# A change to a kernel

A Trainium2 kernel in Tile for eight cores. Each change is traced through the code before it is run; then its result is given, and at the end why.

## The inputs

From the reference program:

~~~python
D_MODEL = 1024
BATCH = 1
SEQ = 512
DEPTH = 2
HEAD_DIM = 64
BLK = 128
GRID_W = 64
WIN_HEADS = 4
WIN_KV_HEADS = 2
WINDOW = 128
MLA_HEADS = 4
MLA_Q_RANK = 256
MLA_KV_RANK = 128
MLA_NOPE = 64
MLA_ROPE = 32
MLA_V = 64
AX_HEADS = 4
AX_KV_HEADS = 2
DIFF_HEADS = 4
DIFF_QK = 32
DIFF_V = 64
A_COLS = (WIN_HEADS + 2 * WIN_KV_HEADS) * HEAD_DIM
B_COLS = MLA_Q_RANK + MLA_KV_RANK + MLA_ROPE
C_COLS = (AX_HEADS + 2 * AX_KV_HEADS) * HEAD_DIM
D_COLS = DIFF_HEADS * (4 * DIFF_QK + DIFF_V)
N_IN = A_COLS + B_COLS + C_COLS + D_COLS
D_MIX = WIN_HEADS * HEAD_DIM + MLA_HEADS * MLA_V + AX_HEADS * HEAD_DIM + DIFF_HEADS * DIFF_V
D_FF = 2816
ROPE_BASE = 10000.0
NORM_EPS = 1e-5
NEG_INF = -1e30
kernel_name = "hybrid_parallel_heads_deepnorm_encoder"
_drawn_inputs = setup_float32
def setup_float32(seed: int = 0) -> dict:
    key = jax.random.key(0)
    ks = jax.random.split(key, 20)
    f32 = jnp.float32
    beta = (8 * DEPTH) ** -0.25
    def nrm(k, shape, scale):
        return jax.random.normal(k, shape, f32) * scale
    return {
        "x": nrm(ks[0], (BATCH, SEQ, D_MODEL), 1.0),
        "w_in": nrm(ks[1], (DEPTH, D_MODEL, N_IN), D_MODEL ** -0.5),
        "win_sink": nrm(ks[2], (DEPTH, WIN_HEADS), 0.5),
        "mla_q_norm": 1.0 + nrm(ks[3], (DEPTH, MLA_Q_RANK), 0.02),
        "mla_w_uq": nrm(ks[4], (DEPTH, MLA_Q_RANK, MLA_HEADS * (MLA_NOPE + MLA_ROPE)), MLA_Q_RANK ** -0.5),
        "mla_kv_norm": 1.0 + nrm(ks[5], (DEPTH, MLA_KV_RANK), 0.02),
        "mla_w_ukv": nrm(ks[6], (DEPTH, MLA_KV_RANK, MLA_HEADS * (MLA_NOPE + MLA_V)), MLA_KV_RANK ** -0.5),
        "ax_q_norm": 1.0 + nrm(ks[7], (DEPTH, HEAD_DIM), 0.02),
        "ax_k_norm": 1.0 + nrm(ks[8], (DEPTH, HEAD_DIM), 0.02),
        "diff_lambda": nrm(ks[9], (DEPTH, 4, DIFF_QK), 0.1),
        "diff_subln": 1.0 + nrm(ks[10], (DEPTH, DIFF_V), 0.02),
        "w_out": nrm(ks[11], (DEPTH, D_MIX, D_MODEL), beta * D_MIX ** -0.5),
        "ffn_w_gu": nrm(ks[12], (DEPTH, 2, D_MODEL, 2 * D_FF), D_MODEL ** -0.5),
        "ffn_w_down": nrm(ks[13], (DEPTH, 2, D_FF, D_MODEL), beta * D_FF ** -0.5),
        "ln_g": 1.0 + nrm(ks[14], (DEPTH, 3, D_MODEL), 0.02),
        "ln_b": nrm(ks[15], (DEPTH, 3, D_MODEL), 0.02),
    }
def setup_float32(seed=0):
    import zlib
    import numpy as np
    out = dict(_drawn_inputs(seed))
    spreads = {}
    factors = {'win_sink': 8.0,
     'mla_q_norm': 8.0,
     'mla_kv_norm': 8.0,
     'ax_q_norm': 8.0,
     'ax_k_norm': 8.0,
     'diff_lambda': 4.214,
     'diff_subln': 8.0}
    for name, (base, spread) in spreads.items():
        noise = np.random.default_rng([zlib.crc32(name.encode()), seed]).standard_normal(out[name].shape)
        drawn = base * np.exp(spread * noise) if base else spread * noise
        out[name] = __import__('jax').numpy.asarray(drawn.astype(out[name].dtype))
    for name, factor in factors.items():
        out[name] = (out[name] * factor).astype(out[name].dtype)
    return out
def setup_inputs():
    return {k: jnp.asarray(v).astype(jnp.bfloat16) for k, v in setup_float32(0).items()}
~~~

## The kernel

This version passes the check below. Parts that the changes do not touch are left out, as marked.

~~~python
import math
import ml_dtypes
import numpy as np
import concourse.bass as bass
from concourse import mybir
F32 = mybir.dt.float32
F16 = mybir.dt.float16
BF16 = mybir.dt.bfloat16
ACT = mybir.ActivationFunctionType
OP = mybir.AluOpType
AX = mybir.AxisListType
NCORE = 8
GROUPS = [list(range(NCORE))]
S = 512
D = 1024
DFF = 2816
FF = DFF // NCORE
OWN = S // NCORE
NCH = 2
CT = OWN // NCH
CN = CT * NCORE
KT = D // 128
EPS = 1e-5
# ... lines 24 to 34 left out
def _host_tables():
# ... lines 36 to 39 left out
    dist_d = (-dist).astype(np.float16)
    dist_a = np.where(dist <= 128, -dist, -1e30).astype(ml_dtypes.bfloat16)
# ... lines 42 to 45 left out
    cc, sc = _angles(pos % 64, 32)
    ac = np.concatenate([cr, cr, cc, cc], 1)
    as_ = np.concatenate([-sr, sr, -sc, sc], 1)
    rope = np.zeros((NCORE, 128, 4, OWN), np.float32)
    for r in range(NCORE):
        sl = slice(r * OWN, (r + 1) * OWN)
        rope[r, :, 0] = np.tile(mc[sl].T, (4, 1))
        rope[r, :, 1] = np.tile(ms[sl].T, (4, 1))
        rope[r, :, 2] = np.tile(ac[sl].T, (2, 1))
        rope[r, :, 3] = np.tile(as_[sl].T, (2, 1))
    rope = rope.reshape(NCORE * 128, 4 * OWN)
# ... lines 57 to 66 left out
    c16 = np.zeros((128, 3 + 4, 128), np.float32)
    c16[:, 0:3] = f[:, 0:3]
    for c in range(2):
        half = i64[:, 32 * c:32 * c + 32]
# ... lines 71 to 73 left out
    cb = np.zeros((128, 9, 128), np.float32)
# ... lines 75 to 84 left out
    cb[0, 8] = 1.0
    sel = np.zeros((128, 4, 2, 96), np.float32)
# ... lines 87 to 92 left out
class Kern:
    def __init__(self, tc, ins, outs, es):
        self.tc, self.nc, self.ins, self.out = tc, tc.nc, ins, outs[0]
        nc = self.nc
        self.const = es(tc.sbuf_pool(name="const", bufs=1))
# ... lines 98 to 102 left out
    def pbig(self):
        return self.big.tile([128, 512], F32, name="pb", tag="pb")
# ... lines 105 to 108 left out
        if self.flip:
            self.nc.vector.tensor_copy(out, in_)
        else:
            self.nc.scalar.copy(out, in_)
    def exchange(self, dst, src, **kw):
# ... lines 114 to 162 stand in the diff
        nc.vector.tensor_copy(vb[:], pv[:])
        vt = self.const.tile([128, 128], F32, name="vt")
        nc.vector.tensor_copy(vt[:], vb[:])
        self.vt = vt
        pr = self.psmall()
        nc.tensor.matmul(pr[:, 0:4], self.cb[:, 5, :], vb[:, 102:106], start=True, stop=True)
        vr = self.const.tile([128, 4], F32, name="vr")
        nc.vector.tensor_copy(vr[:], pr[:, 0:4])
        self.axt = []
        for l in range(2):
            a = self.const.tile([128, 4, OWN], F32, name=f"axt{l}")
            for j in range(2):
# ... lines 175 to 182 stand in the diff
        bc = self.const.tile([128, 264], F32, name="bc")
        nc.vector.tensor_copy(bc[:], pb[:, 0:264])
        sink = self.const.tile([128, 2], F32, name="sink")
        bs = bc[:, 0:8].rearrange("p (l h) -> p l h", l=2)
        for h in range(4):
            nc.vector.tensor_copy(sink[h * 32:(h + 1) * 32], bs[h * 32:(h + 1) * 32, :, h])
        nsink = self.const.tile([128, 2], F32, name="nsink")
        nc.vector.tensor_scalar(nsink[:], sink[:], -1.0, None, OP.mult)
# ... lines 191 to 195 left out
        nc.vector.tensor_reduce(out=ls[:], in_=pr_[:], axis=AX.X, op=OP.add)
        le = self.const.tile([128, 2, 2], F32, name="lamexp")
        nc.scalar.activation(le[:], ls[:], ACT.Exp)
        lamv = self.const.tile([128, 2], F32, name="lamv")
        sub = self.const.tile([128, 2], F32, name="sublng")
        nc.vector.tensor_tensor(lamv[:], le[:, :, 1], le[:, :, 0], OP.subtract)
        self.lam_init = [0.8 - 0.6 * math.exp(-0.3 * l) for l in range(2)]
        for l in range(2):
            nc.vector.tensor_scalar(lamv[:, l:l + 1], lamv[:, l:l + 1], -self.lam_init[l], None, OP.add)
            nc.vector.tensor_scalar(sub[:, l:l + 1], vt[:, 106 + l:107 + l], 1.0 - self.lam_init[l], None, OP.mult)
# ... lines 206 to 228 stand in the diff
        src = ins["ffn_w_gu"][l, i].rearrange("(k p) n -> p k n", p=128)
        q = self.queue
        for s in range(2):
            for k in (0, 4):
                q.append(lambda s=s, k=k: nc.sync.dma_start(
                    out=gu[:, k:k + 4, s, :], in_=src[:, k:k + 4, bass.ds(self.pid * FF + s * DFF, FF)]))
        dn = self.wp.tile([128, 3, D], BF16, name=f"dn{l}{i}", tag=f"dn{i}")
        wd = ins["ffn_w_down"][l, i]
        q.append(lambda: nc.sync.dma_start(out=dn[:, 0:2, :], in_=wd[0:256, :].rearrange("(k p) n -> p k n", p=128)))
        q.append(lambda: nc.sync.dma_start(out=dn[0:96, 2, :], in_=wd[256:352, :]))
        return gu, dn
    def load_in(self, l):
        nc, ins = self.nc, self.ins
# ... lines 242 to 248 left out
        src = ins["w_in"][l].rearrange("(k p) n -> p k n", p=128)
# ... lines 250 to 252 left out
    def load_out(self, l):
        nc, ins = self.nc, self.ins
# ... lines 255 to 265 left out
    def prep_small(self, l, w):
        nc = self.nc
        uqr = self.wp.tile([128, 2, 4, 128], BF16, name=f"uqr{l}", tag="uqr")
        sv = w["uq"][:].rearrange("p k (h c) -> p k h c", c=96)
# ... lines 270 to 283 left out
        for hp in range(2):
            pt = self.small.tile([128, 128], BF16, name="pt", tag="ps")
            nc.tensor.transpose(pt[:], uk[:, hp, :], self.ident_b)
            nc.vector.tensor_copy(ukt[:, hp, :], pt[:])
        w["ukt"], w["uv"] = ukt, uv
    def prep_rot(self, l, w):
        nc = self.nc
# ... lines 291 to 304 stand in the diff
        self.xn = self.const.tile([64, D], BF16, name="xn")
        nc.sync.dma_start(out=self.xn[:], in_=self.ins["x"][0])
    def start_x2(self):
        nc = self.nc
# ... lines 309 to 315 stand in the diff
            nc.vector.tensor_copy(xs[c][:], pt[:, :, c * CT:(c + 1) * CT])
        nc.vector.tensor_copy(self.X[:], pt[:])
        return xs
    def new_xs(self, c):
        return self.act.tile([128, KT, CT], F16, name="xs", tag=f"xs{c}", bufs=1)
    def gather_x(self, c, xs):
        xg = self.act.tile([128, NCORE, KT * CT], F16, name="xg", tag=f"xg{c}", bufs=1)
        self.exchange(xg[:], xs[:].rearrange("p k t -> p (k t)"), repeat="R p f -> S p R f")
        return xg
    def new_x(self):
        return self.act.tile([128, KT, OWN], F32, name="X", tag="X")
    def gu(self, xg, W, h, m):
# ... lines 328 to 335 left out
        sl = self.act.tile([128, CN], F32, name="sl", tag="sl")
# ... lines 337 to 360 left out
    def ln_begin(self, y, c):
        nc, T = self.nc, CT
        cs = slice(c * CT, (c + 1) * CT)
# ... lines 364 to 369 left out
    def ln_stats(self, st):
        nc, T = self.nc, CT
        z, sb = st
        ps = self.psmall()
        for k in range(KT):
            nc.tensor.matmul(ps[:, 0:2 * T], self.cb[:, 1, :], sb[:, :, k, :], start=(k == 0), stop=(k == KT - 1))
        return z, ps
    def ln_fin(self, st, c, l, i, Xn, out16, xl=None):
        nc, T = self.nc, CT
        z, ps = st
        cs = slice(c * CT, (c + 1) * CT)
        sv = self.act.tile([128, 3, T], F32, name="st", tag="st")
        bt = lambda a: a.unsqueeze(1).to_broadcast([128, KT, T])
        li = (l * 3 + i) * KT
        bg = lambda o: self.vt[:, o + li:o + li + KT].unsqueeze(2).to_broadcast([128, KT, T])
        nc.scalar.activation(sv[:, 0, :], ps[:, 0:T], ACT.Square)
        zc = self.act.tile([128, KT, T], F32, name="zc", tag="zc")
        nc.vector.tensor_tensor(zc[:], z[:], bt(ps[:, 0:T]), OP.subtract)
        nc.vector.tensor_tensor(sv[:, 1, :], ps[:, T:2 * T], sv[:, 0, :], OP.subtract)
        self.rsqrt(sv[:, 2, :], sv[:, 1, :])
        nc.vector.tensor_tensor(zc[:], zc[:], bg(0), OP.mult)
        nc.vector.tensor_tensor(zc[:], zc[:], bt(sv[:, 2, :]), OP.mult)
        nc.vector.tensor_tensor(out16, zc[:], bg(48), OP.add)
        if Xn is not None:
            nc.vector.tensor_tensor(Xn[:, :, cs], zc[:], bg(48), OP.add)
        if xl is not None:
            nc.vector.tensor_tensor(xl, Xn[:, :, cs], out16, OP.subtract)
# ... lines 397 to 399 left out
    def ffn_phase(self, l, i, xg, pumps, mid=None):
        nc = self.nc
        W = self.W[l, i]
        h = [self.act.tile([128, 3, CN], F16, name="h", tag="h") for _ in range(2)]
        ys = [self.act.tile([128, NCORE, KT, CT], F16, name="ys", tag="ys") for _ in range(2)]
        pm = iter(pumps)
        for m in range(3):
            self.pump(next(pm), self.gu(xg[0], W, h[0], m))
        self.pump(next(pm), self.gu(xg[1], W, h[1], 0))
        self.down(W, h[0], ys[0], range(4))
        rv0 = self.scatter(ys[0])
        if mid is not None:
            mid()
# ... lines 413 to 435 stand in the diff
            i = 0
            o = slot * T + c * CT
            for part in ((xh, xl) if lo else (xh,)):
                for k in range(KT):
# ... lines 440 to 466 stand in the diff
        VS = m1.tile([64, 512], F16, name="VS")
# ... lines 468 to 483 stand in the diff
        rk = m1.tile([128, 2, T], F32, name="rk")
        self.rsqrt(rk[:].rearrange("p a t -> p (a t)"), ps[:, 0:2 * T])
        ck = m1.tile([128, T], F32, name="ck")
        kr = m1.tile([32, 3, T], F32, name="kr")
        nc.vector.tensor_tensor(kr[:, 0, :], pB[0:32, T:2 * T], self.rope[0:32, 0, :], OP.mult)
        nc.vector.tensor_tensor(kr[:, 1, :], pB[0:32, 2 * T:3 * T], self.rope[0:32, 1, :], OP.mult)
# ... lines 490 to 497 stand in the diff
        nc.scalar.copy(KS2[0:32, 3, :], kr[:, 2, :])
        nc.scalar.copy(KS2[32:64, 3, :], kr[:, 2, :])
        nc.vector.tensor_tensor(KS2[:, 0, :], cc[:, 0, :], rk[:, 1, :], OP.mult)
        nc.vector.tensor_tensor(KS2[:, 2, :], ck[:], KS2[:, 1, :], OP.subtract)
        krl = m1.tile([32, T], F16, name="krl")
        nc.vector.tensor_tensor(krl[:], kr[:, 2, :], KS2[0:32, 3, :], OP.subtract)
        nc.vector.tensor_copy(KS2[64:96, 3, :], krl[:])
        KA2 = m1.tile([128, NCORE, 4 * T], F16, name="KA2")
# ... lines 506 to 512 stand in the diff
            self.W[1, 0] = self.load_ffn(1, 0)
        QN, QA, QC, QD = self.QN, self.QA, self.QC, self.QD
        ev = lambda a: a.rearrange("p (c q) -> p c q", c=2)
        n = 0
# ... lines 517 to 523 stand in the diff
                    nc.vector.tensor_scalar(QA[ps_, :, g, i, :], src, 0.125, None, OP.mult)
                n += 1
        scD = 32.0 ** -0.5
# ... lines 527 to 546 stand in the diff
        pm = iter((2, 2, 2, 1, 1, 1, 1, 1, 1, 1))
        def scores(mms):
            s = self.pbig()
            for n, (lt, rh) in enumerate(mms):
                nc.tensor.matmul(s[:], lt, rh, start=(n == 0), stop=(n == len(mms) - 1))
            return s
        def softmax(s, sink=False):
            nm = self.act.tile([128, 4], F32, name="nm", tag="nm", bufs=4)
            nc.vector.tensor_reduce(out=nm[:, 0:1], in_=s[:], axis=AX.X, op=OP.max, negate=True)
            if sink:
                nc.vector.tensor_tensor(nm[:, 0:1], nm[:, 0:1], self.nsink[:, l:l + 1], OP.min)
            p = self.act.tile([128, 512], F16, name="p", tag="p", bufs=4)
            ex = nc.scalar.activation(p[:], s[:], ACT.Exp, bias=nm[:, 0:1], accum_out=nm[:, 1:2])
# ... lines 560 to 568 stand in the diff
            return dg
        def S(kind, c, t=0):
            fl = lambda a: a.rearrange("p a b q -> p (a b q)")
            if kind == "A":
                s = scores([(fl(QA[:, c]), kv1[:, 0]), (self.cb[0:64, 6 + c, :], self.tab_a[:])])
            elif kind == "D":
                s = scores([(fl(QD[:, t, c]), kv1[:, 1 + t]), (self.c16[0:64, 3 + 2 * c + t, :], self.tab_d[:])])
            elif kind == "C":
                s = scores([(fl(QC[:, c]), kv2[:, 0])])
            else:
                fb = lambda a: a.rearrange("p h q -> p (h q)")
# ... lines 580 to 586 stand in the diff
            else:
                dg = diag(rl)
            B[kind, c, t] = (p, dg)
        def P(kind, c, e):
            pt = self.pbig()
            if kind == "D":
                for t in range(2):
                    p, dg = B[kind, c, t]
                    for j in range(4):
                        o = t * 256 + j * 64
                        nc.tensor.matmul(pt[:, o:o + 64], p[:, j * 128:(j + 1) * 128], dg[:], start=True, stop=True)
            else:
                p, dg = B[kind, c, 0]
                for j in range(4):
                    nc.tensor.matmul(pt[:, j * 128:(j + 1) * 128], p[:, j * 128:(j + 1) * 128], dg[:], start=True, stop=True)
            PT = self.act.tile([128, 512], F16, name="PT", tag="PT", bufs=3)
            self.evac_on(e, PT[:], pt[:])
            B[kind, c, "PT"] = PT
        def O(kind, c):
            PT = B[kind, c, "PT"]
            o = self.psmall()
            cs = C[c]
            if kind in "AC":
# ... lines 610 to 612 left out
                for g in range(2):
                    ps_ = slice(64 * g, 64 * g + 64)
# ... lines 615 to 624 left out
            for i in range(2):
                ps_ = slice(64 * i, 64 * i + 64)
                dst = OD[ps_, :, cs] if kind == "D" else OT[ps_, 2:4, cs]
                self.evac_on(i, dst, ov[ps_, :, i, :])
            if kind == "D":
                sqd = m1.tile([128, 2, CT], BF16, name="sqd", tag=f"sqd{c}")
                nc.scalar.activation(sqd[:], OD[:, :, cs], ACT.Square)
                B["sqd", c] = sqd
        def subln(c):
            ps = self.psmall()
            nc.tensor.matmul(ps[:, 0:2 * CT], self.cb[:, 4, :], B["sqd", c][:], start=True, stop=True)
# ... lines 636 to 642 stand in the diff
            nc.tensor.matmul(ps[:, T:3 * T], self.cf[:, 2, :], sqq[:, 2:4, :], start=True, stop=True)
            rq = m1.tile([128, 3, T], F32, name="rq")
# ... lines 645 to 651 stand in the diff
                for part in range(2):
                    for k in range(2):
                        nc.tensor.matmul(sl(pU, slot), w["uqr"][:, k, slot, :], cqs[:, part, k, :], start=(n == 0), stop=(n == 3))
                        n += 1
            scB = 96.0 ** -0.5
            qn = m1.tile([128, 2, T], F32, name="qn")
            nc.vector.scalar_tensor_tensor(qn[:], sl(pU, 0, 2).rearrange("p (a t) -> p a t", a=2), scB,
                                           rq[:, 0:1, :].to_broadcast([128, 2, T]), OP.mult, OP.mult)
            for i in range(2):
                ps_ = slice(64 * i, 64 * i + 64)
# ... lines 662 to 672 left out
        def q_absorb():
            pA = self.pbig()
            for hp in range(2):
                for part in range(2):
                    nc.tensor.matmul(pA[:, hp * 128:(hp + 1) * 128], w["ukt"][:, hp, :],
                                     QN[:, part, hp, :, :], start=(part == 0), stop=(part == 1))
            pr = self.psmall()
            for h in range(4):
                for part in range(2):
                    nc.tensor.matmul(pr[0:96, h * T:(h + 1) * T], self.sel[:, h, part, :], B["qrs"][:, part, :],
                                     start=(part == 0), stop=(part == 1))
            QB = m1.tile([128, 2, 2, 4, CT], F16, name="QB")
            qv = pA[:, 0:256].rearrange("p (h c q) -> p c h q", h=4, c=2)
            nc.scalar.copy(QB[:, 0], qv)
            nc.vector.tensor_tensor(QB[:, 1], qv, QB[:, 0], OP.subtract)
            QBr = m1.tile([96, 2, 4, CT], F16, name="QBr")
            nc.scalar.copy(QBr[:], pr[0:96, 0:256].rearrange("p (h c q) -> p c h q", h=4, c=2))
            B["QB"], B["QBr"] = QB, QBr
        def q_axial():
            rq = B["rq"]
# ... lines 693 to 700 stand in the diff
                for i in range(2):
                    pi = slice(64 * i, 64 * i + 64)
                    nc.vector.tensor_tensor(QC[ps_, :, g, i, :], ev(c1[pi, g, :]), ev(rq[pi, 1 + g, :]), OP.mult)
        def v_b():
            VB = m1.tile([128, 4, 256], F16, name="VB")
            CH = m1.tile([128, 4, NCORE, 16], F16, name="CH")
            nc.vector.tensor_copy(CH[:], kv2[:, 1])
            for jj in range(2):
                pv = self.pbig()
                for j in range(2):
                    nc.tensor.matmul(pv[:, j * 256:(j + 1) * 256], CH[:, 2 * jj + j].rearrange("p r e -> p (r e)"), w["uv"][:], start=True, stop=True)
                self.evac_on(jj, VB[:, 2 * jj:2 * jj + 2, :].rearrange("p a b -> p (a b)"), pv[:])
            B["VB"] = VB
        def wout(c):
            po = self.psmall()
            for m in range(KT):
                for k in range(8):
# ... lines 718 to 762 stand in the diff
        self.X = Xn
        return [xg0, xg1]
    def store(self, c, xb):
        nc = self.nc
        on = self.act.tile([CT, D], BF16, name="on", tag=f"on{c}", bufs=1)
        pt = self.big.tile([CT, D], BF16, name="pto", tag="pb")
        for k in range(KT):
            nc.tensor.transpose(pt[:, k * 128:(k + 1) * 128], xb[:, k, :], self.ident_b)
        for e in range(2):
            self.evac_on(e, on[:, e * 512:(e + 1) * 512], pt[:, e * 512:(e + 1) * 512])
        og = self.act.tile([128, 2, D], BF16, name="og", tag=f"xg{c}", bufs=1)
        self.exchange(og[:], on[:], repeat="R (j p) f -> S (R p) j f", sizes={"j": 2, "p": 16})
        o = self.out[0].rearrange("(r c j p) n -> c r p j n", r=NCORE, c=NCH, j=2)
        for r in range(NCORE):
            (nc.sync if r % 2 else nc.scalar).dma_start(out=o[c, r], in_=og[r * 16:(r + 1) * 16])
    def run(self, es):
        nc = self.nc
        self.queue = []
# ... lines 781 to 790 stand in the diff
        self.QA = self.const.tile([128, 2, 2, 2, CT], F16, name="QA")
        self.QC = self.const.tile([128, 2, 2, 2, CT], F16, name="QC")
        self.QD = self.const.tile([128, 2, 2, 2, 2, CT], F16, name="QD")
        self.KS2 = self.const.tile([128, 4, OWN], F16, name="KS2")
        nc.vector.memset(self.KS2[96:128, 3, :], 0.0)
        for t in (self.QN, self.QA, self.QC, self.QD):
# ... lines 797 to 815 stand in the diff
                self.ln_fin(st, 0, l, 2, Xn, xs[0][:])
                xg0 = self.gather_x(0, xs[0])
                st = self.ln_stats(self.red(rv1, 1))
                self.ln_fin(st, 1, l, 2, Xn, xs[1][:])
                xg = [xg0, self.gather_x(1, xs[1])]
                self.X = Xn
            else:
                xb = [self.act.tile([128, KT, CT], BF16, name="xb", tag="xb") for _ in range(2)]
                self.ln_fin(st, 0, l, 2, None, xb[0][:])
                st = self.red(rv1, 1)
                self.store(0, xb[0])
                st = self.ln_stats(st)
# ... lines 828 to 834 left out
~~~

## The check

Each version is built for the chip and then run in the instruction-level simulator with its race detector on. The run must end, and the outputs must be finite and agree with the reference within bounds. A version can fail by a data race, a semaphore race, a deadlock, NaN or inf, wrong values, a read of memory that it has not written, or a refusal by the build. The simulator fills memory that was never written with NaN and refuses most reads of bytes that still belong to an earlier tile. Tile gives a tile its slot at its first write; tiles of one tag take their slots in the order in which the code first writes them, while other ready work may be reordered; a deadlock over slots is found when the kernel is built.

## Change 1, to the kernel above

~~~diff
--- before.py
+++ after.py
@@ -114,49 +114,54 @@
         with self.tc.collective(replica_groups=GROUPS, shared_outs=[dst], sems=1) as cc:
             inc = cc.remote_dma_broadcast_einops(dst, src, remote_sem=cc.sems[0], **kw)
             cc.wait_inc(cc.sems[0], inc, acquire=[dst])
-    def constants(self):
+    def constants_a(self):
+        nc = self.nc
+        self.tabs = _host_tables()
+        self.idb = self.const.tile([128, 128], BF16, name="idb")
+        t = nc.inline_tensor(np.ascontiguousarray(self.tabs[5][:, 0:128]), name="tab_id")
+        nc.scalar.dma_start(out=self.idb[:], in_=t[:, :])
+        self.ident_b = self.idb
+    def constants_b(self):
         nc, ins = self.nc, self.ins
-        dist_a, dist_d, rope, sel, c16, cb = _host_tables()
-        pid = nc.scalar.partition_id()
+        dist_a, dist_d, rope, sel, c16, cb = self.tabs
+        pid = self.pid
+        q = self.queue
+        def load(dst, src):
+            q.append(lambda: nc.sync.dma_start(out=dst, in_=src))
+        self.cb = self.const.tile([128, 9, 128], BF16, name="cb")
         self.c16 = self.const.tile([128, 7, 128], F16, name="c16")
-        self.cb = self.const.tile([128, 9, 128], BF16, name="cb")
-        t = nc.inline_tensor(cb, name="tab_cb")
-        nc.scalar.dma_start(out=self.cb[:].rearrange("p a b -> p (a b)"), in_=t[:, :])
-        t = nc.inline_tensor(c16, name="tab_c16")
-        nc.scalar.dma_start(out=self.c16[:].rearrange("p a b -> p (a b)"), in_=t[:, :])
         self.tab_a = self.const.tile([64, 512], BF16, name="tab_a")
         self.tab_d = self.const.tile([64, 512], F16, name="tab_d")
         self.rope = self.const.tile([128, 4, OWN], F32, name="rope")
-        t = nc.inline_tensor(rope, name="tab_rope")
-        nc.scalar.dma_start(out=self.rope[:].rearrange("p a b -> p (a b)"), in_=t[bass.ds(pid * 128, 128), :])
-        t = nc.inline_tensor(dist_a, name="tab_da")
-        nc.scalar.dma_start(out=self.tab_a[:], in_=t[bass.ds(pid * OWN, OWN), :])
-        t = nc.inline_tensor(dist_d, name="tab_dd")
-        nc.scalar.dma_start(out=self.tab_d[:], in_=t[bass.ds(pid * OWN, OWN), :])
         self.sel = self.const.tile([128, 4, 2, 96], F16, name="sel")
-        t = nc.inline_tensor(sel, name="tab_sel")
-        nc.scalar.dma_start(out=self.sel[:].rearrange("p a b c -> p (a b c)"), in_=t[:, :])
+        self.vec = vec = self.const.tile([128, 128], BF16, name="vec")
+        self.row = row = self.const.tile([1, 264], BF16, name="row")
+        nc.gpsimd.memset(vec[:], 0.0)
+        load(self.cb[:].rearrange("p a b -> p (a b)"), nc.inline_tensor(cb, name="tab_cb")[:, :])
+        load(self.c16[:].rearrange("p a b -> p (a b)"), nc.inline_tensor(c16, name="tab_c16")[:, :])
+        load(vec[0:48, :], ins["ln_g"].rearrange("l i (k p) -> (l i k) p", p=128))
+        load(vec[48:96, :], ins["ln_b"].rearrange("l i (k p) -> (l i k) p", p=128))
+        load(vec[96:100, :], ins["mla_q_norm"].rearrange("l (k p) -> (l k) p", p=128))
+        load(vec[100:102, :], ins["mla_kv_norm"][:, :])
+        for r0, name in ((102, "ax_q_norm"), (104, "ax_k_norm"), (106, "diff_subln")):
+            load(vec[r0:r0 + 2, :].rearrange("a (b d) -> a b d", b=2),
+                 ins[name][:, :].unsqueeze(1).to_broadcast([2, 2, 64]))
+        load(row[:, 0:8], ins["win_sink"].rearrange("l h -> (l h)").unsqueeze(0))
+        load(row[:, 8:264], ins["diff_lambda"].rearrange("l a d -> (l a d)").unsqueeze(0))
+        load(self.rope[:].rearrange("p a b -> p (a b)"), nc.inline_tensor(rope, name="tab_rope")[bass.ds(pid * 128, 128), :])
+        load(self.tab_a[:], nc.inline_tensor(dist_a, name="tab_da")[bass.ds(pid * OWN, OWN), :])
+        load(self.tab_d[:], nc.inline_tensor(dist_d, name="tab_dd")[bass.ds(pid * OWN, OWN), :])
+        load(self.sel[:].rearrange("p a b c -> p (a b c)"), nc.inline_tensor(sel, name="tab_sel")[:, :])
         self.ident = self.c16[:, 0, :]
         self.ident_half = self.c16[:, 1, :]
         self.stack = self.c16[:, 2, 0:64]
-        self.ident_b = self.cb[:, 0, :]
+        self.epsb = self.const.tile([128, 1], F32, name="epsb")
+        nc.vector.memset(self.epsb[:], EPS)
+    def constants_c(self):
+        nc, ins = self.nc, self.ins
+        vec, row = self.vec, self.row
         self.cf = self.const.tile([128, 3, 128], F32, name="cf")
         nc.vector.tensor_copy(self.cf[:], self.cb[:, 2:5, :])
-        vec = self.const.tile([128, 128], BF16, name="vec")
-        nc.gpsimd.memset(vec[:], 0.0)
-        q = nc.scalar
-        q.dma_start(out=vec[0:48, :], in_=ins["ln_g"].rearrange("l i (k p) -> (l i k) p", p=128))
-        q.dma_start(out=vec[48:96, :], in_=ins["ln_b"].rearrange("l i (k p) -> (l i k) p", p=128))
-        q.dma_start(out=vec[96:100, :], in_=ins["mla_q_norm"].rearrange("l (k p) -> (l k) p", p=128))
-        q.dma_start(out=vec[100:102, :], in_=ins["mla_kv_norm"][:, :])
-        for half in range(2):
-            cs = slice(64 * half, 64 * half + 64)
-            q.dma_start(out=vec[102:104, cs], in_=ins["ax_q_norm"][:, :])
-            q.dma_start(out=vec[104:106, cs], in_=ins["ax_k_norm"][:, :])
-            q.dma_start(out=vec[106:108, cs], in_=ins["diff_subln"][:, :])
-        row = self.const.tile([1, 264], BF16, name="row")
-        q.dma_start(out=row[:, 0:8], in_=ins["win_sink"].rearrange("l h -> (l h)").unsqueeze(0))
-        q.dma_start(out=row[:, 8:264], in_=ins["diff_lambda"].rearrange("l a d -> (l a d)").unsqueeze(0))
         pv = self.small.tile([128, 128], BF16, name="pv", tag="ps")
         nc.tensor.transpose(pv[:], vec[:], self.ident_b)
         vb = self.const.tile([128, 128], BF16, name="vb")
@@ -175,8 +180,8 @@
                 gc = vt[:, 102 + 2 * j + l: 103 + 2 * j + l]
                 gr = vr[:, 2 * j + l: 2 * j + l + 1]
                 sc = 0.125 if j == 0 else 1.0
-                nc.gpsimd.tensor_scalar(a[:, 2 * j, :], self.rope[:, 2, :], gc, sc, OP.mult, OP.mult)
-                nc.gpsimd.tensor_scalar(a[:, 2 * j + 1, :], self.rope[:, 3, :], gr, sc, OP.mult, OP.mult)
+                nc.vector.tensor_scalar(a[:, 2 * j, :], self.rope[:, 2, :], gc, sc, OP.mult, OP.mult)
+                nc.vector.tensor_scalar(a[:, 2 * j + 1, :], self.rope[:, 3, :], gr, sc, OP.mult, OP.mult)
             self.axt.append(a)
         pb = self.psmall()
         nc.tensor.matmul(pb[:, 0:264], self.cb[0:1, 8, :], row[:], start=True, stop=True)
@@ -206,23 +211,27 @@
         nc.vector.memset(lamv[0:32, :], 1.0)
         nc.vector.memset(lamv[64:96, :], 1.0)
         self.lamv, self.sub = lamv, sub
-        self.epsb = self.const.tile([128, 1], F32, name="epsb")
-        nc.vector.memset(self.epsb[:], EPS)
     def evac_on(self, which, out, in_):
         if which:
             self.nc.scalar.copy(out, in_)
         else:
             self.nc.vector.tensor_copy(out, in_)
-    def pump(self, n, marker=None):
-        for _ in range(n):
+    def sync_dep(self, a, b):
+        self.tc.add_manual_dep(
+            a.ins, b.ins.name,
+            mybir.DependencyInfo(mybir.DependencyClass.Sync, mybir.DependencyReason.DATA),
+            reason="weight load window")
+    def pump(self, n, marker=None, depth=3):
+        sent = []
+        for i in range(n):
             if not self.queue:
                 return
             dma = self.queue.pop(0)()
             if marker is not None:
-                self.tc.add_manual_dep(
-                    dma.ins, marker.ins.name,
-                    mybir.DependencyInfo(mybir.DependencyClass.Sync, mybir.DependencyReason.DATA),
-                    reason="weight load window")
+                self.sync_dep(dma, marker)
+            if len(sent) >= depth and len(self.queue) < 10:
+                self.sync_dep(dma, sent[-depth])
+            sent.append(dma)
     def load_ffn(self, l, i):
         nc, ins = self.nc, self.ins
         gu = self.wp.tile([128, KT, 2, FF], BF16, name=f"gu{l}{i}", tag=f"gu{i}")
@@ -291,14 +300,9 @@
         rot = self.rot
         sv = w["in"][:, :, 896:1312].rearrange("p k (a h e) -> p k a h e", h=2, e=16)
         dv = rot[:, :, 0:416].rearrange("p k (a h e) -> p k a h e", h=2, e=16)
-        n = 0
-        for k in (0, 4):
+        for k in range(KT):
             for h in range(2):
-                for kk in range(2):
-                    kr = slice(k + 2 * kk, k + 2 * kk + 2)
-                    for k1 in range(kr.start, kr.stop):
-                        self.evac_on(n % 2, dv[:, k1, :, h, :], sv[:, k1, :, 1 - h, :])
-                        n += 1
+                nc.vector.tensor_copy(dv[:, k, :, h, :], sv[:, k, :, 1 - h, :])
         w["rot"] = rot
     def start_x(self):
         nc = self.nc
@@ -309,7 +313,7 @@
         self.X = self.act.tile([128, KT, OWN], F32, name="X", tag="X")
         pt = self.big.tile([128, KT, OWN], BF16, name="ptx", tag="pb")
         for k in range(KT):
-            nc.tensor.transpose(pt[:, k, :], self.xn[:, k * 128:(k + 1) * 128], self.cb[0:64, 0, 0:64])
+            nc.tensor.transpose(pt[:, k, :], self.xn[:, k * 128:(k + 1) * 128], self.ident_b[0:64, 0:64])
         xs = []
         for c in range(NCH):
             xs.append(self.new_xs(c))
@@ -413,23 +417,27 @@
         self.pump(next(pm), self.gu(xg[1], W, h[1], 1))
         self.pump(next(pm), self.gu(xg[1], W, h[1], 2))
         self.ln_tables()
+        if (l, i) == (0, 0):
+            self.constants_c()
         st = self.red(rv0, 0)
         self.down(W, h[1], ys[1], range(2))
         st = self.ln_stats(st)
         self.down(W, h[1], ys[1], range(2, 4))
         rv1 = self.scatter(ys[1])
         return st, rv1
+    def mid(self, l, w):
+        self.prep_small(l, w)
     def ln_tables(self):
         self.nc.scalar.preload_act_table_set("natural_log_exp_and_others")
     def mixers(self, l, w, st, rv1, Xn):
         nc = self.nc
         T = OWN
         m1 = self.m1
-        win, rot = w["in"], w["rot"]
+        win = w["in"]
         xh = m1.tile([128, KT, T], F16, name="xh")
         xl = m1.tile([128, KT, T], F16, name="xl")
         C = [slice(0, CT), slice(CT, 2 * CT)]
-        pB, pK, pQB, pQ = (self.pbig() for _ in range(4))
+        pK, pB, pQ1, pQ2 = (self.pbig() for _ in range(4))
         col = lambda c0: (lambda a: a[:, c0:c0 + 128])
         def proj(p, slot, c, c0, w_, lo):
             n = KT * (2 if lo else 1)
@@ -440,27 +448,33 @@
                     nc.tensor.matmul(p[:, o:o + CT], w_[:, k, c0:c0 + 128], part[:, k, C[c]],
                                      start=(i == 0), stop=(i == n - 1))
                     i += 1
-        def proj_k(c):
-            for slot, (c0, ww) in enumerate(((256, win), (1696, win), (1824, win), (1184, win), (288, rot))):
-                proj(pK, slot, c, c0, ww, False)
-            for slot, (c0, ww) in enumerate(((768, win), (896, win), (0, rot))):
-                proj(pB, slot, c, c0, ww, True)
-        def proj_q(c):
-            qs = [(0, win), (128, win), (928, win), (1056, win), (32, rot), (160, rot), (1440, win), (1568, win)]
-            for slot in (0, 1, 6, 7):
-                proj(pQ, slot, c, qs[slot][0], qs[slot][1], False)
-            for slot in range(2):
-                proj(pQB, slot, c, 512 + 128 * slot, win, True)
-            for slot in (2, 3, 4, 5):
-                proj(pQ, slot, c, qs[slot][0], qs[slot][1], False)
+        def proj_k1(c):
+            for slot, c0 in enumerate((256, 1696, 1824)):
+                proj(pK, slot, c, c0, win, False)
+        def proj_k2(c):
+            for slot, c0, ww, lo in ((0, 768, win, True), (3, 1184, win, False), (1, 896, win, True),
+                                     (4, 288, rot, False), (2, 0, rot, True)):
+                proj(pB, slot, c, c0, ww, lo)
+        def proj_q1(c):
+            for slot, c0 in enumerate((0, 128, 1440, 1568)):
+                proj(pQ1, slot, c, c0, win, False)
+        def proj_q2(c):
+            for slot, c0, ww, lo in ((0, 512, win, True), (1, 640, win, True), (2, 928, win, False), (3, 1056, win, False),
+                                     (4, 32, rot, False), (5, 160, rot, False)):
+                proj(pQ2, slot, c, c0, ww, lo)
         self.ln_fin(st, 0, l, 0, Xn, xh[:, :, C[0]], xl[:, :, C[0]])
-        proj_k(0)
+        self.prep_rot(l, w)
+        rot = w["rot"]
+        proj_k1(0)
+        proj_q1(0)
         st = self.red(rv1, 1)
-        proj_q(0)
+        proj_k2(0)
         st = self.ln_stats(st)
+        proj_q2(0)
         self.ln_fin(st, 1, l, 0, Xn, xh[:, :, C[1]], xl[:, :, C[1]])
         self.X = Xn
-        proj_k(1)
+        proj_k1(1)
+        proj_k2(1)
         sl = lambda p, a, b=None: p[:, a * T:(b or a + 1) * T]
         KS1 = m1.tile([128, 3, T], F16, name="KS1")
         KS2 = self.KS2
@@ -468,16 +482,10 @@
         sqk = m1.tile([128, 2, T], F32, name="sqk")
         nc.scalar.copy(KS1[:].rearrange("p a t -> p (a t)"), sl(pK, 0, 3))
         nc.scalar.activation(sqk[:, 0, :], sl(pB, 0), ACT.Square)
-        nc.scalar.activation(sqk[:, 1, :], sl(pK, 3), ACT.Square)
+        nc.scalar.activation(sqk[:, 1, :], sl(pB, 3), ACT.Square)
         KA1 = m1.tile([128, NCORE, 3 * T], F16, name="KA1")
         self.exchange(KA1[:], KS1[:].rearrange("p a t -> p (a t)"), repeat="R p f -> S p R f")
-        pV = self.pbig()
-        for c0, n, o in ((384, 128, 0), (1952, 256, 256), (1312, 128, 128)):
-            for k in range(KT):
-                nc.tensor.matmul(pV[0:64, o:o + n], xh[:, k, :], win[:, k, c0:c0 + n], start=(k == 0), stop=(k == KT - 1))
-        nc.vector.tensor_copy(VS[:], pV[0:64, :])
-        VA = m1.tile([128, 4, 512], F16, name="VA")
-        self.exchange(VA[:], VS[:], repeat="R (j p) c -> S (R p) j c", sizes={"j": 4, "p": 16})
+        proj_q1(1)
         ps = self.psmall()
         nc.tensor.matmul(ps[:, 0:T], self.cf[:, 1, :], sqk[:, 0, :], start=True, stop=True)
         nc.tensor.matmul(ps[:, T:2 * T], self.cf[:, 2, :], sqk[:, 1, :], start=True, stop=True)
@@ -490,8 +498,8 @@
         nc.vector.tensor_tensor(kr[:, 2, :], kr[:, 0, :], kr[:, 1, :], OP.add)
         axt = self.axt[l]
         cc = m1.tile([128, 2, T], F32, name="ckc")
-        nc.vector.tensor_tensor(cc[:, 0, :], sl(pK, 3), axt[:, 2, :], OP.mult)
-        nc.vector.tensor_tensor(cc[:, 1, :], sl(pK, 4), axt[:, 3, :], OP.mult)
+        nc.vector.tensor_tensor(cc[:, 0, :], sl(pB, 3), axt[:, 2, :], OP.mult)
+        nc.vector.tensor_tensor(cc[:, 1, :], sl(pB, 4), axt[:, 3, :], OP.mult)
         nc.vector.tensor_tensor(cc[:, 0, :], cc[:, 0, :], cc[:, 1, :], OP.add)
         nc.vector.scalar_tensor_tensor(ck[:], sl(pB, 0), self.vt[:, 100 + l:101 + l], rk[:, 0, :], OP.mult, OP.mult)
         nc.scalar.copy(KS2[:, 1, :], ck[:])
@@ -506,7 +514,11 @@
         self.exchange(KA2[:], KS2[:].rearrange("p a t -> p (a t)"), repeat="R p f -> S p R f")
         kv1 = KA1[:].rearrange("p r (a j e) -> p a j r e", a=3, j=4)
         kv2 = KA2[:].rearrange("p r (a j e) -> p a j r e", a=4, j=4)
-        proj_q(1)
+        pV = self.pbig()
+        for c0, n, o in ((384, 128, 0), (1952, 256, 256), (1312, 128, 128)):
+            for k in range(KT):
+                nc.tensor.matmul(pV[0:64, o:o + n], xh[:, k, :], win[:, k, c0:c0 + n], start=(k == 0), stop=(k == KT - 1))
+        proj_q2(1)
         wo = self.load_out(l)
         self.W[l, 1] = self.load_ffn(l, 1)
         if l == 0:
@@ -517,7 +529,7 @@
         for g in range(2):
             ps_ = slice(64 * g, 64 * g + 64)
             for i in range(2):
-                src = ev(pQ[64 * i:64 * i + 64, g * T:(g + 1) * T])
+                src = ev(pQ1[64 * i:64 * i + 64, g * T:(g + 1) * T])
                 if n % 2:
                     nc.scalar.mul(QA[ps_, :, g, i, :], src, 0.125)
                 else:
@@ -527,20 +539,15 @@
         for hh in range(2):
             for m in range(2):
                 ps_ = slice(64 * hh + 32 * m, 64 * hh + 32 * m + 32)
-                src = pQ[ps_, 6 * T:8 * T].rearrange("p (t c q) -> p t c q", t=2, c=2)
+                src = pQ1[ps_, 2 * T:4 * T].rearrange("p (t c q) -> p t c q", t=2, c=2)
                 if n % 2:
                     nc.scalar.mul(QD[ps_, :, :, hh, m, :], src, scD)
                 else:
                     nc.vector.tensor_scalar(QD[ps_, :, :, hh, m, :], src, scD, None, OP.mult)
                 n += 1
-        sqq = m1.tile([128, 4, T], F32, name="sqq")
-        nc.scalar.activation(sqq[:, 0:2, :].rearrange("p a t -> p (a t)"), sl(pQB, 0, 2), ACT.Square)
-        nc.scalar.activation(sqq[:, 2:4, :].rearrange("p a t -> p (a t)"), sl(pQ, 2, 4), ACT.Square)
-        cqs = m1.tile([128, 2, 2, T], F16, name="cqs")
-        for k in range(2):
-            g_ = self.vt[:, 96 + 2 * l + k:97 + 2 * l + k]
-            nc.scalar.mul(cqs[:, 0, k, :], sl(pQB, k), g_)
-            nc.vector.scalar_tensor_tensor(cqs[:, 1, k, :], sl(pQB, k), g_, cqs[:, 0, k, :], OP.mult, OP.subtract)
+        nc.vector.tensor_copy(VS[:], pV[0:64, :])
+        VA = m1.tile([128, 4, 512], F16, name="VA")
+        self.exchange(VA[:], VS[:], repeat="R (j p) c -> S (R p) j c", sizes={"j": 4, "p": 16})
         OT = m1.tile([128, 8, T], F16, name="OT")
         OD = m1.tile([128, 2, T], F32, name="OD")
         B = {}
@@ -560,9 +567,7 @@
             self.pump(next(pm), ex)
             if sink:
                 nc.scalar.activation(nm[:, 3:4], self.sink[:, l:l + 1], ACT.Exp, bias=nm[:, 0:1])
-                nc.vector.tensor_tensor(nm[:, 1:2], nm[:, 1:2], nm[:, 3:4], OP.add)
-            nc.vector.reciprocal(nm[:, 2:3], nm[:, 1:2])
-            return p, nm[:, 2:3]
+            return p, nm
         def diag(rl):
             dg = self.act.tile([128, 128], F16, name="dg", tag="dg", bufs=3)
             nc.vector.tensor_scalar(dg[:], self.ident, rl, None, OP.mult)
@@ -580,7 +585,13 @@
                 QB, QBr = B["QB"], B["QBr"]
                 s = scores([(fb(QB[:, 0, c]), kv2[:, 1]), (fb(QB[:, 0, c]), kv2[:, 2]), (fb(QB[:, 1, c]), kv2[:, 1]),
                             (fb(QBr[:, c]), kv2[0:96, 3])])
-            p, rl = softmax(s, kind == "A")
+            B[kind, c, t] = softmax(s, kind == "A")
+        def G(kind, c, t=0):
+            p, nm = B[kind, c, t]
+            if kind == "A":
+                nc.vector.tensor_tensor(nm[:, 1:2], nm[:, 1:2], nm[:, 3:4], OP.add)
+            nc.vector.reciprocal(nm[:, 2:3], nm[:, 1:2])
+            rl = nm[:, 2:3]
             if kind == "D":
                 dg = self.act.tile([128, 64], F16, name="dgd", tag="dgd", bufs=3)
                 nc.vector.tensor_scalar(dg[:], self.stack, rl, self.lamv[:, l:l + 1], OP.mult, OP.mult)
@@ -636,7 +647,17 @@
             rd = m1.tile([128, 2, CT], F32, name="rd", tag=f"rd{c}")
             self.rsqrt(rd[:].rearrange("p a t -> p (a t)"), ps[:, 0:2 * CT])
             nc.vector.scalar_tensor_tensor(OT[:, 6:8, C[c]], OD[:, :, C[c]], self.sub[:, l:l + 1], rd[:], OP.mult, OP.mult)
+        def q_sq():
+            sqq = m1.tile([128, 4, T], F32, name="sqq")
+            nc.scalar.activation(sqq[:].rearrange("p a t -> p (a t)"), sl(pQ2, 0, 4), ACT.Square)
+            cqs = m1.tile([128, 2, 2, T], F16, name="cqs")
+            for k in range(2):
+                g_ = self.vt[:, 96 + 2 * l + k:97 + 2 * l + k]
+                nc.scalar.mul(cqs[:, 0, k, :], sl(pQ2, k), g_)
+                nc.vector.scalar_tensor_tensor(cqs[:, 1, k, :], sl(pQ2, k), g_, cqs[:, 0, k, :], OP.mult, OP.subtract)
+            B["sqq"], B["cqs"] = sqq, cqs
         def q_stats():
+            sqq = B["sqq"]
             ps = self.psmall()
             for k in range(2):
                 nc.tensor.matmul(ps[:, 0:T], self.cf[:, 0, :], sqq[:, k, :], start=(k == 0), stop=(k == 1))
@@ -645,7 +666,7 @@
             self.rsqrt(rq[:].rearrange("p a t -> p (a t)"), ps[:, 0:3 * T])
             B["rq"] = rq
         def q_up():
-            rq = B["rq"]
+            rq, cqs = B["rq"], B["cqs"]
             pU = self.pbig()
             for slot in range(4):
                 n = 0
@@ -693,8 +714,8 @@
             c1 = m1.tile([128, 2, T], F32, name="c1")
             c2 = m1.tile([128, 2, T], F32, name="c2")
             b2 = lambda a: a.unsqueeze(1).to_broadcast([128, 2, T])
-            nc.vector.tensor_tensor(c1[:], sl(pQ, 2, 4).rearrange("p (i t) -> p i t", i=2), b2(axt[:, 0, :]), OP.mult)
-            nc.vector.tensor_tensor(c2[:], sl(pQ, 4, 6).rearrange("p (i t) -> p i t", i=2), b2(axt[:, 1, :]), OP.mult)
+            nc.vector.tensor_tensor(c1[:], sl(pQ2, 2, 4).rearrange("p (i t) -> p i t", i=2), b2(axt[:, 0, :]), OP.mult)
+            nc.vector.tensor_tensor(c2[:], sl(pQ2, 4, 6).rearrange("p (i t) -> p i t", i=2), b2(axt[:, 1, :]), OP.mult)
             nc.vector.tensor_tensor(c1[:], c1[:], c2[:], OP.add)
             for g in range(2):
                 ps_ = slice(64 * g, 64 * g + 64)
@@ -718,45 +739,35 @@
                     nc.tensor.matmul(po[:, m * CT:(m + 1) * CT], wo[:, k, m * 128:(m + 1) * 128], OT[:, k, C[c]],
                                      start=(k == 0), stop=(k == 7))
             return self.ln_begin(po[:, 0:KT * CT].rearrange("p (m t) -> p m t", m=KT), c)
-        q_stats()
-        S("A", 0)
-        S("D", 0, 0)
-        q_up()
-        S("D", 0, 1)
-        q_axial()
-        P("A", 0, 0)
-        q_absorb()
-        S("A", 1)
-        P("D", 0, 1)
-        O("A", 0)
-        v_b()
-        S("C", 0)
-        O("D", 0)
-        S("B", 0)
-        P("A", 1, 0)
-        subln(0)
-        P("C", 0, 1)
-        O("A", 1)
-        S("D", 1, 0)
-        P("B", 0, 0)
-        O("C", 0)
-        S("D", 1, 1)
-        O("B", 0)
-        S("C", 1)
-        st0 = wout(0)
-        P("D", 1, 1)
-        S("B", 1)
-        st0 = self.ln_stats(st0)
-        Xn = self.new_x()
-        xs = [self.new_xs(c) for c in range(2)]
-        O("D", 1)
-        P("C", 1, 0)
-        self.ln_fin(st0, 0, l, 1, Xn, xs[0][:])
-        xg0 = self.gather_x(0, xs[0])
-        subln(1)
-        P("B", 1, 1)
-        O("C", 1)
-        O("B", 1)
+        tiles = [("A", 0, 0), ("D", 0, 0), ("D", 0, 1), ("A", 1, 0), ("C", 0, 0),
+                 ("D", 1, 0), ("B", 0, 0), ("D", 1, 1), ("C", 1, 0), ("B", 1, 0)]
+        qwork = {0: [q_sq], 1: [q_stats, q_axial], 2: [q_up], 3: [q_absorb], 4: [v_b]}
+        first = lambda tile: tile[0] == "D" and tile[2] == 0
+        late = {}
+        N = len(tiles)
+        for n in range(N + 3):
+            if n < N:
+                S(*tiles[n])
+            if 1 <= n <= N:
+                G(*tiles[n - 1])
+            if 2 <= n < N + 2 and not first(tiles[n - 2]):
+                P(tiles[n - 2][0], tiles[n - 2][1], n < 8 or n % 2)
+            if n >= 3 and not first(tiles[n - 3]):
+                O(*tiles[n - 3][:2])
+                if tiles[n - 3][0] == "D":
+                    late[n + 1] = tiles[n - 3][1]
+            if n in late:
+                subln(late[n])
+            for f in qwork.get(n, ()):
+                f()
+            if n == 9:
+                st0 = wout(0)
+            if n == 10:
+                st0 = self.ln_stats(st0)
+                Xn = self.new_x()
+                xs = [self.new_xs(c) for c in range(2)]
+                self.ln_fin(st0, 0, l, 1, Xn, xs[0][:])
+                xg0 = self.gather_x(0, xs[0])
         st1 = self.ln_stats(wout(1))
         self.ln_fin(st1, 1, l, 1, Xn, xs[1][:])
         xg1 = self.gather_x(1, xs[1])
@@ -781,10 +792,11 @@
         self.W = {}
         self.pid = nc.sync.partition_id()
         self.start_x()
-        self.constants()
+        self.constants_a()
         self.W[0, 0] = self.load_ffn(0, 0)
-        self.pump(6)
+        self.pump(4)
         xs = self.start_x2()
+        self.constants_b()
         self.m1 = es(self.tc.sbuf_pool(name="mix", bufs=1))
         self.rot = self.wp.tile([128, KT, 512], BF16, name="rot")
         self.QN = self.const.tile([128, 2, 2, 2, OWN], F16, name="QN")
@@ -797,19 +809,18 @@
             nc.vector.memset(t[:], 0.0)
         nc.vector.memset(self.rot[:, :, 416:512], 0.0)
         ET = mybir.EngineType
-        with self.tc.manual_schedule(engines={ET.PE, ET.Activation}):
+        with self.tc.manual_schedule(engines={ET.PE, ET.Activation, ET.DVE}):
             self.body(xs)
     def body(self, xs):
         xg = [self.gather_x(c, xs[c]) for c in range(2)]
         w = self.load_in(0)
         for l in range(2):
-            st, rv1 = self.ffn_phase(l, 0, xg, (2, 2, 2, 0, 2, 2) if l == 0 else (2, 2, 2, 2, 1, 1),
-                                     mid=lambda: self.prep_small(l, w))
-            self.prep_rot(l, w)
+            st, rv1 = self.ffn_phase(l, 0, xg, (99, 0, 0, 0, 0, 0) if l == 0 else (2, 2, 1, 0, 99, 0),
+                                     mid=lambda: self.mid(l, w))
             xg = self.mixers(l, w, st, rv1, self.new_x())
             if l == 0:
                 w = self.load_in(1)
-            st, rv1 = self.ffn_phase(l, 1, xg, (1, 1, 1, 1, 1, 1))
+            st, rv1 = self.ffn_phase(l, 1, xg, (2, 2, 2, 0, 2, 1))
             if l == 0:
                 Xn = self.new_x()
                 xs = [self.new_xs(c) for c in range(2)]
~~~

### Trace

1. Diff, in order.
 - `constants` splits into `constants_a` (new const tile `idb`), `constants_b` (loads queued on sync) and `constants_c` (transposes, `cf`, `vt`, `axt`, `lamv`).
 - The `axt` products move from gpsimd to vector; `epsb` moves to `constants_b`.
 - `pump` gains `depth` and extra sync edges.
 - `prep_rot` uses vector only, and is called inside `mixers`.
 - `start_x2` uses `ident_b`.
 - `constants_c` is called in FFN (0,0).
 - Projections are regrouped into pK, pB, pQ1 and pQ2 (tag `pb`).
 - The `pV`/`VA` exchange moves after KA2; the proj_q steps move.
 - `softmax` splits, its second half becoming `G`; `q_sq` is new; the hand order becomes a loop over `tiles`.
 - Pump counts change; DVE joins `manual_schedule`.

2. Constants: who writes before the first read? `self.queue = []` and `self.pid = nc.sync.partition_id()` precede `constants_b`, and the loads run on sync, the engine of that pid. `load` is a function, so each lambda holds its own `dst, src`. `start_x2` reads `self.ident_b[0:64, 0:64]`, which is `idb`, filled in `constants_a` from `tabs[5][:, 0:128]`. The sixth table is `cb`, two-dimensional since its load uses "p (a b)", and its block 0 was the old identity. The name and bytes agree.

3. Queue in FFN (0,0). `load_ffn(0,0)` appends 4 + 2 = 6; `pump(4)` sends the four gu pieces; 2 dn pieces stay. `constants_b` appends cb, c16, two ln, two mla, three norms, two row, rope, two dist and sel: 15. `load_in(0)` follows. `pump(99)` comes after the first `gu`, which reads gu and xg[0] and needs no constant in the printed lines. So dn, the constants and the layer 0 weights are all traced before `down`, `mid` and `constants_c`. `ln_stats` reads `cb` later; `ln_fin` reads `vt` in `mixers`, after `constants_c`. Does `prep_small` read `vt`, since `mid` precedes `constants_c`? Its printed lines read w["uq"], `uk` and `ident_b`; some are left out.

4. Queue for layer 1. Let load_out queue a items. Mixers 0 queues a + 12 and pumps 2·3 + 7 = 13, as before. Before `mid` of layer 1 the old code pumped 6 in FFN (0,1) and 2+2+2+2 = 8, making 14. The new code pumps 2+2+2+0+2+1 = 9 and then 2+2+1+0 = 5, again 14. So the same items are written before `prep_small`. The later `99` empties the queue before `prep_rot`. For dn of (0,1), the pumps before the first `down` are 6, against 4 before. `wout(0)` now follows all ten `S`, so all 13 pumps, against 12 before. No weight read moves ahead of its load.

5. `sync_dep(dma, sent[-depth])`: can it close a cycle? In `pump(4)` the fourth DMA waits for the first. In `pump(99)` only the late ones wait, on a DMA sent three earlier. Every edge points backwards and carries the argument order of the old call. No cycle.

6. vec rows: 0:48, 48:96, 96:100, 100:102, then 102, 104 and 106, two rows each. The destination [2,2,64] takes a broadcast source [2,2,64]; the Trainium skill's DMA page allows a source to repeat. The same two halves are written. Vector `tensor_scalar` with a pointer scalar and an immediate on SBUF tiles is an ordinary form.

7. PSUM layout. pB slots 0–4 hold 768, 896, rot 0, 1184 and rot 288: 5·64 = 320 fp32 columns, inside 512. Readers: `kr` takes T:2T (896) and 2T:3T (rot 0); `sqk` takes slots 0 and 3, `cc` slots 3 and 4; `ck` takes slot 0. pQ1 slots 2,3 hold 1440 and 1568, read at 2T:4T. pQ2 slots 0–5: `q_sq` squares 0–3 into `sqq`, 256 columns; `q_axial` reads 2–3 and 4–5. The Trainium skill's PSUM page says a first matmul clears the bits of the whole bank in its quadrants. Does a group get cut? `proj` finishes each slot's sum before the next starts, and interleaved groups lie in other tiles. Data survives a clear of bits, so finished sums stand.

8. `rot` is a free name in the closures, assigned by `rot = w["rot"]` before `proj_k2(0)`; `prep_rot` covers columns 0:416 for all eight k and both h. Slot 4 reads 288:416.

9. Slots of `pb`. First writes run pK, pQ1, pB, pQ2. pV is written after the last reads of pK (`KS1`) and pB (`cc`, `ck`, `kr`), so pQ1, pQ2 and pV are then live, fewer than the old five. In the loop only pQ2 outlives its step, until `q_axial` at n = 1; the others are evacuated before the next in code order.

10. The loop, n = 0: S(A,0), q_sq. n = 1: S(D,0,0), G(A,0), q_stats, q_axial. n = 2: S(D,0,1), G, P(A,0), q_up, with `rq` and `cqs` set. n = 3: S(A,1), O(A,0), q_absorb. n = 4: S(C,0), QC ready since n = 1; P(D,0); v_b. n = 6: S(B,0), QB ready since n = 3; subln(0). n = 9: S(B,1), P(D,1), O(B,0), then wout(0): A0 at 3, D0 with subln at 6, C0 at 7, B0 at 9. n = 11: subln(1). n = 12: O(B,1), then wout(1). `B` holds each key before its reader.

11. Tag `p`, bufs=4: D(1,0) is tile 5 and is read only by P at n = 9, yet S(B,1) writes the tenth p earlier in that trip. Is that a slot deadlock? Live then are tiles 5, 7, 8 and the new one; tile 6 was read by P at n = 8, so four slots suffice from a free pool. Even if it waited for tile 5, that wait would be ACT's exp on PE's P, whose inputs dg came from G at n = 6 and n = 8; PE's scores ahead of P do not need that exp. No cycle either way.

12. Other tags. `nm` (4) is live from S to the next trip's G. `dg` (3) is live one trip. `dgd` (3): D00 and D01 end at n = 4, D10 and D11 at n = 9, so the fourth write at n = 8 finds a free slot. `PT` (3) overlaps by two.

13. DVE in code order: does it wait on something later? PE, ACT and DVE all follow one trace, and every slot user checked above releases earlier in it. `red` waits on other cores, whose order is the same. `constants_c` before `red` waits on queued loads and other work traced before it. VA's exchange moves after KA2 on every core alike, and O first reads VA at n = 3.

14. Space: `idb` adds 256 bytes per partition; the other tiles were there before. The total cannot be formed.

15. Weighing: the riskiest access is the tenth `p` at n = 9, closed by tile 6's P at n = 8; second is layer 1's `prep_small`, closed by 14 pumps against 14. No fault is found on the printed lines, so a pass is forecast, with doubt left for the hidden lines of `prep_small` and the pools.

Verdict before the run: it passes the check (chance of passing: 81 in 100).

### Result

The version passed the check.

## Why change 1 passed

A near version read memory that it had not written, or went out of bounds:

~~~text
concourse.bass_interp.WorkerFailure: Worker process crashed during simulation: 1 (exit code 1), 2 (exit code 1), 3 (exit code 1), 4 (exit code 1), 5 (exit code 1), 6 (exit code 1), 7 (exit code 1), 8 (exit code 1)
Worker 1 raised RuntimeError: Attempt to read data for sbuf tensor win1_1577 (id: 161) accessed memory that's potentially conflicting with
- win0_177 (line 257, id: 32)
(The other workers' errors are in this exception's `raised`, and on stderr.)
~~~

From that version to this one:

~~~diff
--- before.py
+++ after.py
@@ -224,5 +224,5 @@
     def pump(self, n, marker=None, depth=3):
         sent = []
-        for _ in range(n):
+        for i in range(n):
             if not self.queue:
                 return
@@ -230,5 +230,5 @@
             if marker is not None:
                 self.sync_dep(dma, marker)
-            if len(sent) >= depth:
+            if len(sent) >= depth and len(self.queue) < 10:
                 self.sync_dep(dma, sent[-depth])
             sent.append(dma)
@@ -816,10 +816,10 @@
         w = self.load_in(0)
         for l in range(2):
-            st, rv1 = self.ffn_phase(l, 0, xg, (99 if l == 0 else 2, 2, 1, 0, 2, 0),
+            st, rv1 = self.ffn_phase(l, 0, xg, (99, 0, 0, 0, 0, 0) if l == 0 else (2, 2, 1, 0, 99, 0),
                                      mid=lambda: self.mid(l, w))
             xg = self.mixers(l, w, st, rv1, self.new_x())
             if l == 0:
                 w = self.load_in(1)
-            st, rv1 = self.ffn_phase(l, 1, xg, (2, 2, 1, 0, 2, 0))
+            st, rv1 = self.ffn_phase(l, 1, xg, (2, 2, 2, 0, 2, 1))
             if l == 0:
                 Xn = self.new_x()
~~~

The weakest place is the layer 1 weight queue, because each load is traced only when `pump` pops it. Any read of `win1` traced earlier finds bytes no DMA has filled.

Let load_out queue a entries and load_in(1) queue b. Mixers 0 adds a + 12 and pumps 13, leaving a - 1; b more follow. The near version then sends 2+2+1+0+2+0 = 7 in the second FFN of layer 0 and 7 in the first of layer 1: 14 before `self.prep_rot(l, w)` and the projections read `w["in"]`. The kernel before change 1 sent 6 + 10 = 16 there and passed, so 14 falls two short of a count known to suffice.

The message names `win1_1577` still holding `win0_177`: the bytes read had not yet been rewritten. It does not name the reader; likely that is `prep_rot` or an early projection.

In the passing version 9 + 5 = 14 go out before `mid`, then the `99` in `(2, 2, 1, 0, 99, 0)` empties the queue before `mixers` is called. For the reads of `w["in"]` in `mixers` that removes dependence on a and b, whose lines are left out. The rule comes from the code (`self.queue.pop(0)()`) and the message. The relaxed `depth` edge only orders DMAs already sent; its separate effect was not run.

On a chip. No chip run of this version is shown, and a pass in the simulator leaves that open.

The trace in hindsight. The forecast was right. Step 4 decided it: "The later `99` empties the queue before `prep_rot`", which is exactly what the near version lacked. Its counts recheck: 13 pumps in mixers 0, then 9 + 5 = 14 before `mid`, as in the old 6 + 8.

Step 15 ranked the tenth `p` first and named `prep_small` second, while the near failure fell on `win1`; step 4 had already closed that read.

Step 3 on `prep_small`, and the a in step 4, rested on left-out lines; the pass settles the doubt about `vt` for this run, and that the build found room and no slot deadlock.

To carry over. When loads are issued from a queue by counted pumps, recount the pumps traced before the first read of each queued weight, in every layer, or look for a pump that drains the queue before that read.
